# A change to a kernel

A Trainium2 kernel in Tile. Each change is traced through the code before it is run; then its result is given, and at the end why.

## The inputs

From the reference program:

~~~python
D_MODEL = 1024
BATCH = 1
SEQ = 256
DEPTH = 2
N_MIXERS = 2
A_CONFIGS = ((128, 1), (512, 4), (2048, 16))
A_GROUPS = len(A_CONFIGS)
A_HEADS = 16
A_HEAD_DIM = D_MODEL // A_HEADS
A_WIDTH = A_HEADS * A_HEAD_DIM
N_BUCKETS = 32
MAX_DISTANCE = 2048
B_HEADS = 4
B_DK = D_MODEL // 2 // B_HEADS
B_DV = D_MODEL // B_HEADS
B_QK = B_HEADS * B_DK
B_V = B_HEADS * B_DV
B_GATE_RANK = 16
B_TAU = 16.0
B_CHUNK = 64
B_IN = 2 * B_QK + B_V + B_GATE_RANK + B_V
D_FF = 2816
CONV_W = 3
EPS = 1e-6
NEG_INF = -1e30
N_A = (DEPTH + 1) // 2
N_B = DEPTH // 2
kernel_name = "hybrid_dilated_gla_convffn"
_drawn_inputs = setup_inputs
def setup_inputs(seed: int = 0) -> dict:
    key = jax.random.key(seed)
    ks = jax.random.split(key, 24)
    f32 = jnp.float32
    nrm = lambda k, shape, s: jax.random.normal(k, shape, f32) * s
    D = D_MODEL
    return {
        "x": nrm(ks[0], (BATCH, SEQ, D), 1.0),
        "c": nrm(ks[1], (BATCH, D), 1.0),
        "w_in_a": nrm(ks[2], (N_A, D, A_GROUPS * 3 * A_WIDTH), D ** -0.5),
        "w_out_a": nrm(ks[3], (N_A, A_WIDTH, D), A_WIDTH ** -0.5),
        "rel_bias": nrm(ks[4], (N_BUCKETS, A_GROUPS * A_HEADS), 0.5),
        "w_in_b": nrm(ks[5], (N_B, D, B_IN), D ** -0.5),
        "w_gate_b": nrm(ks[6], (N_B, B_GATE_RANK, B_QK), B_GATE_RANK ** -0.5),
        "b_gate_b": nrm(ks[7], (N_B, B_QK), 0.1),
        "gnorm_b": 1.0 + nrm(ks[8], (N_B, B_DV), 0.02),
        "w_out_b": nrm(ks[9], (N_B, B_V, D), B_V ** -0.5),
        "norm_mix": 1.0 + nrm(ks[10], (DEPTH, D), 0.02),
        "norm_ffn": 1.0 + nrm(ks[11], (DEPTH, D), 0.02),
        "w_ada": nrm(ks[12], (DEPTH, D, 6 * D), 0.5 * D ** -0.5),
        "b_ada": nrm(ks[13], (DEPTH, 6 * D), 0.02),
        "w_up": nrm(ks[14], (DEPTH, D, 2 * D_FF), D ** -0.5),
        "conv_w": nrm(ks[15], (DEPTH, CONV_W, 2 * D_FF), CONV_W ** -0.5),
        "conv_b": nrm(ks[16], (DEPTH, 2 * D_FF), 0.02),
        "w_down": nrm(ks[17], (DEPTH, D_FF, D), D_FF ** -0.5),
        "norm_final": 1.0 + nrm(ks[18], (D,), 0.02),
    }
def setup_inputs(seed=0):
    import zlib
    import numpy as np
    out = dict(_drawn_inputs(seed))
    spreads = {}
    factors = {'b_gate_b': 6.001,
     'gnorm_b': 8.0,
     'norm_mix': 6.756,
     'norm_ffn': 6.659,
     'conv_b': 6.834,
     'norm_final': 2.894}
    for name, (base, spread) in spreads.items():
        noise = np.random.default_rng([zlib.crc32(name.encode()), seed]).standard_normal(out[name].shape)
        drawn = base * np.exp(spread * noise) if base else spread * noise
        out[name] = __import__('jax').numpy.asarray(drawn.astype(out[name].dtype))
    for name, factor in factors.items():
        out[name] = (out[name] * factor).astype(out[name].dtype)
    return out
~~~

## The kernel

This version passes the check below. Parts that the changes do not touch are left out, as marked.

~~~python
import math
from contextlib import ExitStack, contextmanager
import numpy as np
import concourse.bass as bass
import concourse.tile as tile
from concourse import mybir
from concourse.masks import make_identity
from concourse._compat import with_exitstack
F32 = mybir.dt.float32
EXP_LN = "natural_log_exp_and_others"
F32R = mybir.dt.float32r
U32 = mybir.dt.uint32
AF = mybir.ActivationFunctionType
ALU = mybir.AluOpType
P = 128
D = 1024
T = 256
KT = D // P
E = 64
NPAIR = 8
NG = 3
FF = 2816
NFF = FF // P
NH_B = 4
CH = 64
EPS = 1e-6
NEG = -1e30
CONFIGS = ((128, 1), (512, 4), (2048, 16))
N_BUCKETS = 32
MAX_DISTANCE = 2048
ROWS = ((0, 512), (2, 128), (1, 128))
NROW = 768
KEYS = T + 2 * CH
C_BADA = 0
C_NMIX = C_BADA + 96
C_NFFN = C_NMIX + 16
C_NFIN = C_NFFN + 16
C_BG = C_NFIN + 8
C_GN = C_BG + 4
C_CW = C_GN + 2
C_CB = C_CW + 2 * 3 * 44
C_END = C_CB + 2 * 44
ADA_ORDER = [x for kt in range(KT) for x in ((0, kt), (1, kt))]
# ... lines 44 to 47 left out
def trunk(ctx: ExitStack, tc: tile.TileContext, I, out):
    nc = tc.nc
    PSUM = bass.MemoryType.PSUM
    const = ctx.enter_context(tc.tile_pool(name="const", bufs=1))
    state = ctx.enter_context(tc.tile_pool(name="state", bufs=1))
    wraw = ctx.enter_context(tc.tile_pool(name="wraw", bufs=4))
    wspl = ctx.enter_context(tc.tile_pool(name="wspl", bufs=3))
    tmp = ctx.enter_context(tc.tile_pool(name="tmp", bufs=3))
    psum = ctx.enter_context(tc.tile_pool(name="psum", bufs=2, space=PSUM))
    dram = ctx.enter_context(tc.tile_pool(name="dram", bufs=1, space=bass.MemoryType.DRAM))
    cycle = iter("pstspsts" * 1000)
    def bank(name="ps", tag=None):
        tag = tag or next(cycle)
        return psum.tile([P, 512], F32, tag=tag, name=name, bufs={"p": 2, "s": 4, "t": 2}[tag])
    mm = nc.tensor.matmul
    def exp_ln_after(last):
        with tc.issue_after(last.ins):
            nc.scalar.preload_act_table_set(EXP_LN)
    c_row = wspl.tile([P, 2048], F32, tag="whi", name="c_row")
    nc.scalar.dma_start(c_row[:1, :D], I["c"])
    x_all = state.tile([P, KT, T], F32, name="x_all")
    x = [x_all[:, kt, :] for kt in range(KT)]
    for i in range(2):
        nc.sync.dma_start(x_all[:, 4 * i : 4 * i + 4, :], I["xR"][:, 4 * i : 4 * i + 4, :])
    small = const.tile([P, C_END], F32, name="small")
    nc.scalar.dma_start(small[:, :C_CW], I["small"][:, :C_CW])
    tab = const.tile([33, 48], F32, name="tab")
    nc.scalar.dma_start(tab[:32, :], I["rel_bias"])
    nc.vector.memset(tab[32:33, :], 1.0)
    oh = wspl.tile([P, 2048], F32, tag="whi", name="oh")
    nc.scalar.dma_start(oh[:33, :NROW], I["onehot"])
    def col(at):
        return small[:, at : at + 1]
    ones_d = const.tile([P, P], F32, name="ones_d")
    nc.vector.memset(ones_d, 1.0 / D)
    eps = const.tile([P, 1], F32, name="eps")
    nc.vector.memset(eps, EPS)
    ident = const.tile([P, P], F32, name="ident")
    make_identity(nc, ident)
    one_b = const.tile([P, 32], F32, name="one_b")
    def scale_terms(sub):
        at = C_BADA + 24 * sub + 8
        b = small[:, at : at + 96].rearrange("p (l k) -> p l k", l=2)[:, :, 0:KT]
        g = small[:, (C_NMIX, C_NFFN)[sub] :][:, 0:16].rearrange("p (l k) -> p l k", l=2)
        return nc.vector.scalar_tensor_tensor(one_b[:, 16 * sub : 16 * sub + 16].rearrange("p (l k) -> p l k", l=2), b, 1.0, g,
                                              op0=ALU.add, op1=ALU.mult)
    c_bc = const.tile([P, D], F32, name="c_bc")
    for n in range(2):
        ps = bank("cb", "t")
        last_c = mm(ps, ones_d[:1, :], c_row[:1, 512 * n : 512 * n + 512], start=True, stop=True)
        silu = nc.scalar.activation(c_bc[:, 512 * n : 512 * n + 512], ps, AF.Silu, scale=float(D))
    mod = {}
    def ada_chunk(l, n, dmas=1):
        raw = wraw.tile([P, 2048], F32, tag="raw", name="ada_raw")
        for i in range(dmas):
            c = slice(2048 * i // dmas, 2048 * (i + 1) // dmas)
            nc.sync.dma_start(raw[:, c], I["w_ada"][l, n][:, c])
        for s in range(2):
            piece, kt = ADA_ORDER[2 * n + s]
            dot = tmp.tile([P, 1], F32, tag="dot", name="dot", bufs=4)
            w = raw[:, D * s : D * s + D]
            nc.vector.tensor_tensor_reduce(
                w, w, c_bc, op0=ALU.mult, op1=ALU.add, scale=1.0, scalar=0.0, accum_out=dot,
            )
            m = state.tile([P, 1], F32, tag=f"mod{l}{piece}{kt}", name="mod")
            b = col(C_BADA + 48 * l + 8 * piece + kt)
            if piece in (1, 4):
                g = col((C_NMIX if piece == 1 else C_NFFN) + 8 * l + kt)
                b1 = (16 if piece == 4 else 0) + 8 * l + kt
                last = nc.scalar.activation(m, dot, AF.Identity, scale=g, bias=one_b[:, b1 : b1 + 1])
            else:
                last = nc.scalar.activation(m, dot, AF.Identity, bias=b)
            mod[l, piece, kt] = m
        return last
    last_load, copied, last_lo = [None], [None], [None]
    def split(src, n, dmas=1, after=((), ()), late=(), low=()):
        raw = wraw.tile([P, 2048], F32, tag="raw", name="raw")
        for i in range(dmas):
            c = slice(n * i // dmas, n * (i + 1) // dmas)
            last_load[0] = nc.sync.dma_start(raw[:, c], src[:, c])
        hi = wspl.tile([P, 2048], F32R, tag="whi", name="whi")
        lo = wspl.tile([P, 2048], F32R, tag="wlo", name="wlo")
        for i in range(0, n, n // 2):
            c = slice(i, i + n // 2)
            with behind(*after[i > 0]):
                copied[0] = nc.scalar.copy(hi[:, c], raw[:, c])
        for i in range(0, n, n // 2):
            c = slice(i, i + n // 2)
            with behind(*(late if i else low)):
                last_lo[0] = nc.vector.tensor_tensor(lo[:, c], raw[:, c], hi[:, c].bitcast(F32), op=ALU.subtract)
        return hi, lo
    def mm3(ps, a, b, start, stop):
        mm(ps, a[0], b[0], start=start, stop=False)
        mm(ps, a[0], b[1], start=False, stop=False)
        return mm(ps, a[1], b[0], start=False, stop=stop)
    def hpart(name, dt, n=KT):
        return [state.tile([P, T], dt, tag=f"{name}{k}", name=name) for k in range(n)]
    norm_ops = []
    def rstd_of(squares, n=D, tag=None):
        ps = bank("ms", tag)
        for i, sq in enumerate(squares):
            a = mm(ps[:, :T], ones_d, sq, start=(i == 0), stop=(i == len(squares) - 1))
        ln = tmp.tile([P, T], F32, tag="ln", name="ln", bufs=2)
        nc.scalar.activation(ln, ps[:, :T], AF.Ln, bias=eps[:, 0:1], scale=D / n)
        r = tmp.tile([P, T], F32, tag="rstd", name="rstd", bufs=2)
        norm_ops[:] = a, nc.scalar.activation(r, ln, AF.Exp, scale=-0.5)
        return r
    sums = {}
    def add_square(kt):
        sq = tmp.tile([P, T], F32, tag="sq", name="sq")
        i = nc.scalar.activation(sq, x[kt], AF.Square)
        def add(part, other):
            acc = tmp.tile([P, T], F32, tag="sqacc", name="sqacc")
            last_sum[:] = [(nc.gpsimd if kt < 3 else nc.vector).tensor_tensor(acc, sums[part], other, op=ALU.add)]
            sums[part] = acc
        part = 2 if kt < 3 else kt // 7
        if kt in (0, 3, 7):
            sums[part] = sq
        else:
            add(part, sq)
        if kt == 5:
            add(0, sums[2])
            sixth[1:] = last_sum
        if kt < 6:
            squared[0] = i
    def shift(pool, columns):
        pad = pool.tile([P, columns], F32, tag=f"pad{len(pads)}", name="pad")
        pads.append(pad)
# ... lines 176 to 179 left out
    def by_residue(ap):
        return ap.rearrange("p (i r) -> p r i", r=4)
    def in_order(ap):
        return ap.rearrange("p (r i) -> p i r", r=4)
    def grouped(ap):
        return ap.rearrange("p (r i) -> p r i", r=4)
    def as_tokens(ap):
        return ap.rearrange("p (i r) -> p i r", r=4)
# ... lines 188 to 190 left out
    def behind(*those):
        with ExitStack() as st:
            for i in those:
                st.enter_context(tc.issue_after(i.ins))
            yield
    def normed(l, sub, r, kt):
        xr = tmp.tile([P, T], F32, tag="xr", name="xr")
        a, sh = mod[l, 3 * sub + 1, kt], mod[l, 3 * sub, kt]
        nc.vector.scalar_tensor_tensor(xr, x[kt], a[:, 0:1], r, op0=ALU.mult, op1=ALU.mult)
        hi, lo = h_hi[kt][:, :], h_lo[kt][:, :]
        i = nc.scalar.activation(hi, xr, AF.Identity, bias=sh[:, 0:1])
        j = nc.vector.scalar_tensor_tensor(
            lo, xr, sh[:, 0:1], hi.bitcast(F32), op0=ALU.add, op1=ALU.subtract
        )
        chain[kt] = chain[7] = i, j
        return h_hi[kt], h_lo[kt]
    def keep_warm(n):
        ps = bank("warm")
        for i in range(n):
            mm(ps[:, :P], ones_d, ones_d, start=True, stop=True)
    early_x = [state.tile([P, T + 16], F32, tag=f"ex{k}", name="early_x") for k in range(KT)]
    last_x, last_sum = [None, None], []
    def shift_columns(l, sub):
        with behind(*chain[7]):
            for kt in range(KT):
                nc.scalar.copy(early_x[kt][:, T : T + 1], mod[l, 3 * sub, kt])
    sixth = [None]
    def scale(l, sub, kt):
        i = nc.scalar.mul(early_x[kt][:, 0:T], x[kt], mod[l, 3 * sub + 1, kt][:, 0:1])
        if kt == 5:
            sixth[:1] = [i]
    def load_early(src):
        early = wraw.tile([P, 2048], F32, tag="raw", name="raw")
        nc.sync.dma_start(early[:, 0 : KT * P], src[:, 0 : KT * P])
        return early
    def all_normed(l, sub, tag, early):
        ps = bank("early", tag)
        def products(tiles):
            for kt in tiles:
                mm(ps[:, 0 : T + 1], early[:, P * kt : P * kt + P], early_x[kt][:, 0 : T + 1],
                   start=(kt == 0), stop=(kt == KT - 1))
        products(range(2))
        r = rstd_of([sums[0], sums[1]], tag="p")
        with behind(norm_ops[0]):
            products(range(2, KT))
        def whole(out):
            dot = tmp.tile([P, 1], F32, tag="dot", name="dot", bufs=4)
            nc.scalar.copy(dot, ps[:, T : T + 1])
            nc.vector.tensor_tensor(out, ps[:, 0:T], r, op=ALU.mult)
            nc.scalar.activation(out, out, AF.Identity, bias=dot[:, 0:1])
            return out
        return [normed(l, sub, r, kt) for kt in range(KT)], whole
    def residual(l, sub, kt, ps):
        g = mod[l, 3 * sub + 2, kt]
        with behind(*(last_sum if kt == 7 else ())):
            i = last_x[kt // 7] = nc.vector.scalar_tensor_tensor(x[kt], ps, g[:, 0:1], x[kt], op0=ALU.mult, op1=ALU.add)
        if kt < 6:
            squared[1] = i
    def parts(w, at, n=P):
        return w[0][:, at : at + n], w[1][:, at : at + n]
    rows_d = dram.tile([16, NROW], F32, name="rows_d")
    at_pool = tc.tile_pool(name="att", bufs=2)
    att = at_pool.__enter__()
    shift(att, 24)
    rows = att.tile([16, NROW], F32, tag="pt", name="rows")
    def load_bias(u):
        r, both = rows_d[:, :], []
        for hh in range(2):
            b = att.tile([P, KEYS + 2], F32, tag=f"bias{hh}", name="bias")
            at = r.offset + (2 * u + hh) * NROW
            for odd in range(2):
                own = slice(CH * odd, CH * odd + CH)
                nc.sync.dma_start(b[own, 2 * CH :], bass.AP(r.tensor, at + odd, [[4, CH], [1, T + 2]]))
                nc.sync.dma_start(b[own, 0 : 2 * CH].rearrange("p (g x) -> p g x", g=2),
                                  bass.AP(r.tensor, at + 512, [[1, CH], [P, 2], [1, CH]]))
            both.append(b[:, :])
        return both
    sq = wspl.tile([P, 2048], F32, tag="wlo", name="sq").rearrange("p (k t) -> p k t", k=KT)
    with behind(last_c):
        keep_warm(4)
    nc.vector.tensor_tensor(sq[:, 0:4, :], x_all[:, 0:4, :], x_all[:, 0:4, :], op=ALU.mult)
    with behind(silu):
        for i in (4, 6):
            last_sq = nc.scalar.activation(sq[:, i : i + 2, :], x_all[:, i : i + 2, :], AF.Square)
    for n in (0, 4):
        for m in (2, 1):
            last_add = nc.vector.tensor_tensor(sq[:, n : n + m, :], sq[:, n : n + m, :], sq[:, n + m : n + 2 * m, :], op=ALU.add)
        if n == 0:
            with behind(last_add):
                last_add = scale_terms(0)
    exp_ln_after(last_sq)
    r = rstd_of([sq[:, 0, :], sq[:, 4, :]])
    rows_ps, at = [], 0
    with behind(norm_ops[0]):
        keep_warm(3)
        for i, (g, n) in enumerate(ROWS):
            c = slice(at, at + n)
            ps = bank("rows", "tts"[i])[:16, 0:n]
            rows_ps.append((ps, c))
            mm(ps, tab[:, 16 * g : 16 * g + 16], oh[:33, c], start=True, stop=True)
            at += n
    first = norm_ops[1], last_add
    w0, h = [], []
    for kt in range(KT):
        with behind(*first):
            term = ada_chunk(0, kt, dmas=1 if kt else 2)
        h.append(normed(0, 0, r, kt))
        if kt:
            w0.append(split(I["w0"][kt], 15 * P))
        else:
            with behind(chain[0][1]):
                w0.append(split(I["w0"][kt], 15 * P, 2, after=((term,), (chain[0][0],))))
            with behind(copied[0]):
                for ps, c in rows_ps:
                    nc.scalar.copy(rows[:, c], ps)
            first = (last_lo[0],)
        if kt == 1:
            scale_terms(1)
    with tc.issue_after(last_load[0].ins):
        nc.sync.dma_start(rows_d, rows)
# ... lines 311 to 313 left out
    def next_ada():
        if rest:
            ada_chunk(*rest.pop(0))
    heads = [slice(E * hh, E * hh + E) for hh in range(2)]
    def scores(q, k):
        s = [bank("s", "s") for _ in range(4)]
        for h in range(2):
            n = T + 2 * h
            for i, (a, b) in enumerate(((0, 0), (1, 0), (0, 1))):
                for hh, e in enumerate(heads):
                    last = mm(s[2 * h + hh][:, 0:n], q[0][a][e, P * h : P * h + P], k[0][b][e, 0:n], start=(i == 0), stop=(i == 2))
        own_keys = [(h, g, hh, odd) for h in range(2) for g in (1, 2) for hh, odd in ((0, 0), (1, 1), (0, 1), (1, 0))]
        with behind(last):
            for h, g, hh, odd in own_keys:
                at = T + 2 * h + CH * (g - 1)
                e, to = heads[hh], slice(CH * odd, CH * odd + CH)
                own = slice(P * h + CH * odd, P * h + CH * odd + CH)
                last = mm(s[2 * h + hh][to, at : at + CH], q[g][e, own], k[g][e, own], start=True, stop=True)
        return s, last
    def probabilities(s, bias):
        m = tmp.tile([P, 16], F32, tag="m", name="m")
        normed_p = []
        prob = [att.tile([P, KEYS + 2], F32, tag="prob", name="prob", bufs=6) for _ in range(4)]
        for i in range(4):
            h, b = i // 2, bias[i % 2]
            n = KEYS + 2 * h
            back = bass.AP(b.tensor, b.offset + n - 1, [b.ap[0], [-1, n]])
            nc.vector.tensor_tensor_reduce(
                prob[i][:, 0:n], s[i][:, 0:n], back,
                op0=ALU.add, op1=ALU.max, scale=1.0, scalar=-3e38, accum_out=m[:, i : i + 1],
            )
        for h in range(2):
            rs, n = slice(2 * h, 2 * h + 2), KEYS + 2 * h
            nc.vector.tensor_scalar(m[:, 4:8][:, rs], m[:, 0:4][:, rs], -1.0, None, op0=ALU.mult)
            for i in (2 * h, 2 * h + 1):
                c = prob[i][:, 0:n]
                nc.scalar.activation(c, c, AF.Exp, bias=m[:, 4 + i : 5 + i], accum_out=m[:, 8 + i : 9 + i])
            nc.vector.reciprocal(m[:, 12:16][:, rs], m[:, 8:12][:, rs])
            for i in (2 * h, 2 * h + 1):
                f = m[:, 12 + i : 13 + i]
                pn = att.tile([P, KEYS], F32, tag="pn", name="pn", bufs=4)
                nc.vector.tensor_scalar(grouped(pn[:, 0:T]), by_residue(prob[i][:, 0:T]), f, None, op0=ALU.mult)
                nc.vector.tensor_scalar(pn[:, T:KEYS], prob[i][:, T + 2 * h : n], f, None, op0=ALU.mult)
                normed_p.append(pn)
        return normed_p, att.tile([P, 4, KEYS], F32, tag="pt", name="pt")
    def turn(tiles, normed_p, pt):
        for i in tiles:
            t = bank("t", "t")
            for j in range(3):
                c = slice(P * j, P * j + P)
                last = nc.tensor.transpose(t[:, c], normed_p[i][:, c], ident)
            (nc.vector.tensor_copy if i % 2 else nc.scalar.copy)(pt[:, i, :], t[:, 0:KEYS])
        return last
    def outputs(u, v, pt):
        po = bank("po", "t")
        for n in range(2):
            for hh, e in ((1, heads[1]), (0, heads[0])):
                mm(po[e, :T].rearrange("p (a b) -> p a b", a=2), v[n][:, e], pt[:, hh::2, P * n : P * n + P], start=(n == 0), stop=False)
        for r in range(4):
            for hh, e in enumerate(heads):
                at = P * (r % 2) + P + E * hh
                last = mm(po[e, CH * r : CH * r + CH], v[r // 2][:, at : at + E],
                   pt[:, r // 2 * 2 + hh, T + CH * (r % 2) : T + CH * (r % 2) + CH], start=False, stop=(r == 3))
        hi = att.tile([P, T], F32R, tag=f"ohi{u}", name="ohi", bufs=1)
        lo = att.tile([P, T], F32R, tag=f"olo{u}", name="olo", bufs=1)
        src, hv, lv = in_order(po[:, :T]), as_tokens(hi), as_tokens(lo)
        nc.scalar.copy(hv, src)
        nc.vector.tensor_tensor(lv, src, hv.bitcast(F32), op=ALU.subtract)
        o_hi.append(hi)
        o_lo.append(lo)
        return last
    last_q = [None]
    def evacuate(q, k, g, pq, pk):
        if g:
            last_q[0] = nc.scalar.mul(q[g], pq, 0.125)
            return nc.vector.tensor_copy(k[g], pk)
        qh, ql = q[0]
        nc.scalar.mul(qh, pq, 0.125)
        nc.vector.scalar_tensor_tensor(ql, pq, 0.125, qh.bitcast(F32), op0=ALU.mult, op1=ALU.subtract)
        pk = in_order(pk)
        kh, kl = (as_tokens(z[:, 0:T]) for z in k[0])
        nc.scalar.copy(kh, pk)
        return nc.vector.tensor_tensor(kl, pk, kh.bitcast(F32), op=ALU.subtract)
    def by_group(v, pv):
        copy = nc.scalar.copy
        top, low = slice(0, CH), slice(CH, P)
        copy(v[top, 0 : 2 * P], pv[top, 0 : 2 * P])
        copy(v[low, :].rearrange("p (g x) -> p g x", g=3)[:, ::2, :], pv[low, 0 : 3 * P].rearrange("p (g x) -> p g x", g=3)[:, ::2, :])
        copy(v[low, P : 2 * P], pv[top, 2 * P : 3 * P])
        copy(v[top, 2 * P : 3 * P], pv[low, P : 2 * P])
    def new_qk():
        q = [[att.tile([P, T], F32R, tag=f"q0{i}", name="q") for i in range(2)]]
        k = [[att.tile([P, T + 2], F32R, tag=f"k0{i}", name="k") for i in range(2)]]
        for z in k[0]:
            nc.gpsimd.memset(z[:, T:].bitcast(F32), 0.0)
        for g in (1, 2):
            q.append(att.tile([P, T], F32, tag=f"q{g}", name="q"))
            k.append(att.tile([P, T], F32, tag=f"k{g}", name="k"))
        return q, k
    def values(u, half, pv):
        with behind(*chain[7]):
            w = split(I["wv"][u - 1, half], 1536)
        for k4 in range(4):
            kt = 4 * half + k4
            wv = parts(w, 384 * k4, 384)
            for t in range(2):
                ht = [y[:, P * t : P * t + P] for y in h[kt]]
                end = mm3(pv[t][:, :384], ht, wv, kt == 0, kt == KT - 1)
        return end
    def queries(u, g, q, k, tag="p", after=()):
        w = split(I["wqk"][u - 2, g], 2048, after=(after, after))
        pqk = bank("pqk", tag)
        pq, pk = pqk[:, :T], pqk[:, T:]
        for kt in range(KT):
            s, e = kt == 0, kt == KT - 1
            mm3(pq, parts(w, 2 * P * kt), h[kt], s, False)
            end = mm3(pk, parts(w, 2 * P * kt + P), h[kt], False, e)
            if kt == 3:
                middle = end
        with behind(evacuate(q, k, g, pq, pk)):
            next_ada()
        return middle, end
    def by_groups(pv):
        v = [att.tile([P, NG * P], F32, tag=f"v{t}", name="v") for t in range(2)]
        for n in range(2):
            by_group(v[n], pv[n])
        return v
    def bias_of(u):
        with tc.issue_after(last_load[0].ins):
            return load_bias(u)
    b0 = [bank("pqk", tg) for tg in "ssspp"]
    pqk0 = [b[:, T * i : T * i + T] for b in b0[:3] for i in range(2)]
    pv = b0[3:]
    b1 = [bank("pqk", tg) for tg in "stt"]
    pqk1 = [b[:, T * i : T * i + T] for b in b1 for i in range(2)]
    for kt in range(KT):
        s, e = kt == 0, kt == KT - 1
        for i in range(2 * NG):
            mm3(pqk0[i], parts(w0[kt], P * i), h[kt], s and i % 2 == 0, e and i % 2 == 1)
        wv = parts(w0[kt], 6 * P, NG * P)
        for t in range(2):
            ht = [y[:, P * t : P * t + P] for y in h[kt]]
            mm3(pv[t][:, : NG * P], ht, wv, s, e)
        for i in range(2 * NG):
            mm3(pqk1[i], parts(w0[kt], 9 * P + P * i), h[kt], s and i % 2 == 0, e and i % 2 == 1)
    qk0, qk1 = new_qk(), new_qk()
    v = by_groups(pv)
    for qk, pqk, g in ((qk0, pqk0, 0), (qk1, pqk1, 0), (qk0, pqk0, 1), (qk0, pqk0, 2), (qk1, pqk1, 1), (qk1, pqk1, 2)):
        evacuate(*qk, g, pqk[2 * g], pqk[2 * g + 1])
    pv = [bank("pv", "p") for _ in range(2)]
    end = values(1, 0, pv)
    bias = bias_of(0)
    with behind(end):
        s, last = scores(*qk0)
    with behind(last):
        values(1, 1, pv)
    v0, v = v, by_groups(pv)
    before = probabilities(s, bias)
    qk = new_qk()
    with behind(last):
        end = queries(2, 0, *qk, tag="t", after=last_q)
    bias = bias_of(1)
    with behind(end[1]):
        turn((0, 1), *before)
        s, last = scores(*qk1)
    with behind(last):
        turn((2, 3), *before)
        outputs(0, v0, before[1])
    before = probabilities(s, bias)
    for u in range(2, NPAIR):
        if u > 2:
            bias = bias_of(u)
            qk = new_qk()
            with behind(last):
                queries(u, 0, *qk)
        middle, end = queries(u, 1, *qk)
        if u == 2:
            bias = bias_of(u)
            with tc.issue_after(last_load[0].ins):
                nc.sync.dma_start(x_all, I["xT"])
        with behind(middle):
            turn((0, 1), *before)
        with behind(end):
            turned = turn((2, 3), *before)
        queries(u, 2, *qk)
        pv = [bank("pv", "p") for _ in range(2)]
        end = values(u, 0, pv)
        if u < NPAIR - 1:
            end = values(u, 1, pv)
        with behind(end, turned):
            s, last = scores(*qk)
        with behind(last):
            last = outputs(u - 1, v, before[1])
        if u == NPAIR - 1:
            with behind(last):
                values(u, 1, pv)
        v = by_groups(pv)
        before = probabilities(s, bias)
    def between(n, kt):
        if (n, kt) == (0, 3):
            turn((0, 1), *before)
        elif (n, kt) == (0, 6):
            turn((2, 3), *before)
        elif (n, kt) == (1, 3):
            outputs(NPAIR - 1, v, before[1])
    def project(src, o_of, l, sub, between=None):
        ends = []
        shift_columns(l, 1)
        def tile_of(n):
            ps = [bank("py", ("sppt" if between else "ppst")[n])] * 2
            if n == 3:
                ps[1] = bank("py", "s")
            return split(src[n], 2048), ps
        def products(n, w, ps, order):
            for kt, i in order:
                with behind(*(ends[n - 2 :][:1] if (n, kt) == (2, 2) else ())):
                    e = mm3(ps[i][:, T * i : T * i + T], parts(w, 2 * P * kt + P * i), o_of(kt),
                            kt == 0 and (n == 3 or i == 0), kt == KT - 1 and (n == 3 or i == 1))
                if between and i == 1 and n < 2:
                    with behind(e):
                        between(n, kt)
            return e
        def leave(n, ps):
            for i in range(2):
                residual(l, sub, 2 * n + i, ps[i][:, T * i : T * i + T])
                add_square(2 * n + i)
                scale(l, 1, 2 * n + i)
        order = [(kt, i) for kt in range(KT) for i in range(2)]
        first = []
        if between:
            first = [tile_of(n) for n in range(2)]
            for n in range(2):
                products(n, *first[n], order[:-2])
        for n in range(4):
            w, ps = first[n] if n < len(first) else tile_of(n)
            if n == 3:
                order.sort(key=lambda x: x[1])
            ends.append(products(n, w, ps, order[-2:] if n < len(first) else order))
            if n == 3:
                early = load_early(I["w_up"][l, 0])
# ... lines 554 to 560 left out
    def ffn(l, early):
# ... lines 562 to 565 left out
        with tc.tile_pool(name=f"ffn{l}", bufs=2) as pool:
            shift(pool, 16)
            g_hi = [pool.tile([P, T], F32R, tag=f"ghi{i}", name="ghi", bufs=1) for i in range(NFF)]
            g_lo = [pool.tile([P, T], F32R, tag=f"glo{i}", name="glo", bufs=1) for i in range(NFF)]
            shift(pool, 8)
            level = {kt: [pool.tile([P, T], F32R, tag=f"lv{kt}{s}", name="lv", bufs=1) for s in range(2)] for kt in (6, 7)}
            for i in range(NFF):
# ... lines 573 to 577 left out
                if i == 0:
# ... lines 579 to 584 left out
                    with behind(*chain[5]):
                        pu = [whole(pool.tile([P, T], F32, tag="u", name="u")), pab[:, :T]]
# ... lines 587 to 598 left out
                for s in range(2):
                    f = i + NFF * s
                    cw = [col(C_CW + 132 * l + 44 * j + f) for j in range(3)]
                    r = pool.tile([P, T], F32, tag=f"r{s}", name="r")
# ... lines 603 to 609 left out
                sa = pool.tile([P, T], F32, tag="sa", name="sa")
                silu = nc.scalar.activation(sa, ab[0], AF.Silu)
                g32 = pool.tile([P, T], F32, tag="g32", name="g32")
# ... lines 613 to 643 left out
    gl_pool = tc.tile_pool(name="gla", bufs=1)
    gla = gl_pool.__enter__()
    def gt(shape, name, dt=F32, bufs=1, tag=None):
        return gla.tile(shape, dt, tag=tag or name, name=name, bufs=bufs)
# ... lines 648 to 652 left out
    PARTS = ((0, 1), (1, NH_B - 1))
# ... lines 654 to 665 left out
    def log_gates():
        with behind(*chain[5]):
            w_gl = split(I["w_glr"], 7 * 16 + P)
        ps = bank("glr", "t")
        for kt in range(KT):
            mm3(ps[:, :T], parts(w_gl, 16 * kt), h[kt], kt == 0, kt == KT - 1)
        glr = gt([16, T], "glr")
        glr_copy.append(nc.vector.tensor_copy(glr, ps[:16, :T]))
        shift(gla, 8)
        return [gates_of(*part, glr) for part in PARTS]
    def gates_of(first, n, glr):
        def new(name, tag, columns=n * T):
            return gt([P, columns], name, tag=f"{tag}{min(first, 1)}")
# ... lines 679 to 687 left out
        nc.scalar.activation(ea, ea, AF.Exp, scale=-1.0)
        nc.scalar.activation(ea, ea, AF.Ln, bias=1.0)
# ... lines 690 to 694 left out
        last = cs3[:, :, CH - 1 : CH]
# ... lines 696 to 699 left out
        nc.scalar.activation(e_d, dl, AF.Exp, scale=1.0 / 16)
        nc.scalar.activation(e_q, cs, AF.Exp, scale=-1.0 / 16)
        nc.scalar.activation(e_k, cs, AF.Exp, scale=1.0 / 16)
# ... lines 703 to 705 left out
    pv = [[bank("pv", tg) for _ in range(2)] for tg in "ps"]
# ... lines 707 to 742 left out
        part = min(hd, 1)
# ... lines 744 to 750 left out
        ps = bank("kdt", "t")
# ... lines 752 to 781 left out
    def output(hd, *state):
        normed_output(hd, products(hd, *state))
# ... lines 784 to 796 left out
    def normed_output(hd, po, after=()):
        sq = gt([P, 2 * T], "osq", bufs=1)
        nc.scalar.activation(sq, po, AF.Square)
        acc = gt([P, T], "oacc", bufs=1)
        nc.vector.tensor_tensor(acc, sq[:, 0:T], sq[:, T : 2 * T], op=ALU.add)
        with behind(*after):
            rr = rstd_of([acc], 256, "s")
        on = gt([P, 2, T], f"on{hd}")
        for et in range(2):
            nc.vector.scalar_tensor_tensor(on[:, et, :], po[:, T * et : T * et + T], col(C_GN + et), rr,
                                           op0=ALU.mult, op1=ALU.mult)
        o_n.append(on)
    r_g = []
    def level_tiles():
        tiles = []
        for tag in ("A0", "B0", "C0", "cs0"):
            tiles.append(gt([P, T], "lv", F32R, tag=tag))
            with behind(turned_keys[0]):
                nc.scalar.copy(tiles[-1], h[len(tiles) // 3][1 - len(tiles) % 2])
        return tiles[0:2], tiles[2:4]
# ... lines 817 to 820 left out
        for kt in range(KT):
# ... lines 822 to 868 left out
    ps = bank("ms")
    nc.vector.tensor_scalar(x[7], x[7], col(C_NFIN + 7), None, op0=ALU.mult)
    def turned(tiles):
        for kt in tiles:
            for t, own in enumerate(halves):
                i = nc.tensor.transpose(y_ps[t][kt // 4][:, P * (kt % 4) : P * (kt % 4) + P], x[kt][:, own], ident)
        return i
    def mean_square(parts):
        for part in parts:
            for t, own in enumerate(halves):
                i = mm(ps[:, 2 * t : 2 * t + 2], sums[part][:, own], ones_d[:, 0:2], start=(part == t == 0), stop=(part == t == 1))
        return i
    with behind(last_pd[0]):
        last = mean_square([0])
    with behind(last):
        last = turned(range(2))
    with behind(last):
        last = mean_square([1])
    with behind(last):
        turned(range(2, KT))
    ln = tmp.tile([P, 4], F32, tag="m", name="ln")
    nc.scalar.activation(ln, ps[:, 0:4], AF.Ln, bias=eps[:, 0:1])
    r = tmp.tile([P, 4], F32, tag="m", name="rstd")
    nc.scalar.activation(r, ln, AF.Exp, scale=-0.5)
    y = wspl.tile([P, 2048], F32, tag="whi", name="y")
    for half in range(2):
        for t, own in enumerate(halves):
            c = slice(512 * half, 512 * half + 512)
            d = y[:, D * t : D * t + D][:, c]
            if t:
                nc.vector.tensor_scalar(d, y_ps[t][half], r[:, 2:3], None, op0=ALU.mult)
            else:
                nc.scalar.mul(d, y_ps[t][half], r[:, 0:1])
            (nc.sync if t or not half else nc.scalar).dma_start(out[own, c], d)
def _bias_onehot():
    oh = np.zeros((33, NROW), np.float32)
    exact = N_BUCKETS // 2
    at = 0
    for g, size in ROWS:
        window, dilation = CONFIGS[g]
        dist = np.arange(512) - 255 if g == 0 else 4 * (np.arange(P) - 63)
        n = np.maximum(dist, exact).astype(np.float32)
        large = exact + (
            np.log(n / np.float32(exact)) / np.float32(math.log(MAX_DISTANCE / exact)) * np.float32(N_BUCKETS - exact)
        ).astype(np.int32)
        bucket = np.where(dist < exact, dist, np.minimum(large, N_BUCKETS - 1))
        ok = (dist >= 0) & (dist <= window) & (dist % dilation == 0) & (dist < T)
        for j in range(size):
            oh[bucket[j] if ok[j] else 32, at + j] = 1.0 if ok[j] else NEG
        at += size
    return oh
def _laid_out(a):
    A = {}
    def vec(v):
        return v.reshape(-1, P).T
    A["c"] = a["c"]
    A["small"] = np.concatenate(
        [vec(a[n]) for n in ("b_ada", "norm_mix", "norm_ffn", "norm_final", "b_gate_b", "gnorm_b", "conv_w", "conv_b")],
        axis=1,
    )
    xT = a["x"][0].T.reshape(KT, P, T).transpose(1, 0, 2)
    A["xT"], A["xR"] = xT, xT.reshape(P, KT, T // 4, 4).swapaxes(2, 3).reshape(P, KT, T)
    wa = a["w_ada"].reshape(2, D, 6, KT, P)
    wa = np.stack([wa[:, :, p, k, :] for p, k in ADA_ORDER], axis=1)
    A["w_ada"] = wa.reshape(2, 24, 2, D, P).transpose(0, 1, 4, 2, 3).reshape(2, 24, P, 2 * D)
    A["rel_bias"] = a["rel_bias"]
    A["onehot"] = _bias_onehot()
    w = a["w_in_a"][0].reshape(KT, P, NG, 3, NPAIR, P)
    qk = w[:, :, :, 0:2]
    A["w0"] = np.concatenate(
        [
            qk[:, :, :, :, 0].reshape(KT, P, 6 * P),
            w[:, :, :, 2, 0].reshape(KT, P, 3 * P),
            qk[:, :, :, :, 1].reshape(KT, P, 6 * P),
        ],
        axis=2,
    )
    A["wqk"] = qk[:, :, :, :, 2:].transpose(4, 2, 1, 0, 3, 5).reshape(6, NG, P, 2048)
    A["wv"] = w[:, :, :, 2, 1:].reshape(2, 4, P, NG, 7, P).transpose(4, 0, 2, 1, 3, 5).reshape(7, 2, P, 1536)
    def pairs(w):
        n = w.shape[1] // 256
        return w.reshape(KT, P, n, 256).transpose(2, 1, 0, 3).reshape(n, P, 2048)
    A["w_out_a"] = pairs(a["w_out_a"][0])
    A["w_out_b"] = pairs(a["w_out_b"][0])
    wu = a["w_up"].reshape(2, KT, P, 2, NFF, P)
    A["w_up"] = wu.transpose(0, 4, 2, 1, 3, 5).reshape(2, NFF, P, 2048).copy()
    A["w_up"][:, 0] = wu[..., 0, :].transpose(0, 2, 3, 1, 4).reshape(2, P, 2048)
    wd = a["w_down"].reshape(2, 2, 11, P, KT, P)
    A["w_down"] = wd.transpose(0, 4, 1, 3, 2, 5).reshape(2, KT, 2, P, 11 * P)
    wb = a["w_in_b"][0]
    wqk = wb[:, 0:1024].reshape(KT, P, 2, NH_B, P)
    A["w_qk_b"] = wqk.transpose(3, 1, 0, 2, 4).reshape(NH_B, P, 2048).copy()
    A["w_qk_b"][0] = wqk[:, :, :, 0].transpose(1, 2, 0, 3).reshape(P, 2048)
    A["w_v_b"] = wb[:, 1024:2048].reshape(4, 2, P, D).transpose(0, 2, 1, 3).reshape(4, P, 2 * D)
    A["w_glr"] = wb[:, 2048:2064].reshape(KT, P, 16).transpose(1, 0, 2).reshape(P, KT * 16)
    A["w_glr"] = np.pad(A["w_glr"], ((0, 0), (0, P - 16)))
    A["w_r_b"] = pairs(wb[:, 2064:])
    A["w_gate"] = a["w_gate_b"][0]
    s, t = np.arange(P)[:, None], np.arange(P)[None, :]
    A["causal"] = np.stack([(s // CH == t // CH) & (s <= t)] * 2, axis=1).astype(np.float32)
    return {k: np.ascontiguousarray(v) for k, v in A.items()}
def build(arrays):
    import concourse.bacc as bacc
    nc = bacc.Bacc("TRN2", target_bir_lowering=False, num_devices=1, dynamic_dma_scratch_size=4096)
    I = {
        k: nc.dram_tensor(f"in_{k}", v.shape, mybir.dt.from_np(v.dtype), kind="ExternalInput").ap()
        for k, v in arrays.items()
    }
    out = nc.dram_tensor("out_y", (T, D), F32, kind="ExternalOutput").ap()
    with tile.TileContext(nc, schedule_with_timeline_sim=True) as tc:
        trunk(tc, I, out)
    return nc
def kernel(**inputs):
    from concourse.bass_utils import run_bass_kernel_spmd
    arrays = _laid_out({k: np.asarray(v) for k, v in inputs.items()})
    nc = build(arrays)
    r = run_bass_kernel_spmd(nc, [{f"in_{k}": v for k, v in arrays.items()}], core_ids=[0])
    y = r.results[0]["out_y"]
    return np.ascontiguousarray(y.reshape(1, T, D))
~~~

## The check

Each version is built for the chip and then run in the instruction-level simulator with its race detector on. The run must end, and the outputs must be finite and agree with the reference within bounds. A version can fail by a data race, a semaphore race, a deadlock, NaN or inf, wrong values, a read of memory that it has not written, or a refusal by the build. The simulator fills memory that was never written with NaN and refuses most reads of bytes that still belong to an earlier tile. Tile gives a tile its slot at its first write; tiles of one tag take their slots in the order in which the code first writes them, while other ready work may be reordered; a deadlock over slots is found when the kernel is built.

## Change 1, to the kernel above

~~~diff
--- before.py
+++ after.py
@@ -65,6 +65,8 @@
             nc.scalar.preload_act_table_set(EXP_LN)
     c_row = wspl.tile([P, 2048], F32, tag="whi", name="c_row")
     nc.scalar.dma_start(c_row[:1, :D], I["c"])
+    c_col = const.tile([P, 2 * KT], F32, name="c_col")
+    nc.scalar.dma_start(c_col, I["c_col"])
     x_all = state.tile([P, KT, T], F32, name="x_all")
     x = [x_all[:, kt, :] for kt in range(KT)]
     for i in range(2):
@@ -91,24 +93,39 @@
         g = small[:, (C_NMIX, C_NFFN)[sub] :][:, 0:16].rearrange("p (l k) -> p l k", l=2)
         return nc.vector.scalar_tensor_tensor(one_b[:, 16 * sub : 16 * sub + 16].rearrange("p (l k) -> p l k", l=2), b, 1.0, g,
                                               op0=ALU.add, op1=ALU.mult)
+    def keep_warm(n):
+        ps = bank("warm")
+        for i in range(n):
+            mm(ps[:, :P], ones_d, ones_d, start=True, stop=True)
+    keep_warm(4)
     c_bc = const.tile([P, D], F32, name="c_bc")
     for n in range(2):
         ps = bank("cb", "t")
         last_c = mm(ps, ones_d[:1, :], c_row[:1, 512 * n : 512 * n + 512], start=True, stop=True)
         silu = nc.scalar.activation(c_bc[:, 512 * n : 512 * n + 512], ps, AF.Silu, scale=float(D))
+    silu_c = const.tile([P, 2 * KT], F32, name="silu_c")
+    silu = nc.scalar.activation(silu_c, c_col, AF.Silu)
     mod = {}
     def ada_chunk(l, n, dmas=1):
         raw = wraw.tile([P, 2048], F32, tag="raw", name="ada_raw")
         for i in range(dmas):
             c = slice(2048 * i // dmas, 2048 * (i + 1) // dmas)
             nc.sync.dma_start(raw[:, c], I["w_ada"][l, n][:, c])
+        if (l, n) == (0, 0):
+            ps = bank("mod", "t")
+            for i in range(2 * KT):
+                mm(ps[:, 2 * (i % 2) : 2 * (i % 2) + 2], raw[:, P * i : P * i + P], silu_c[:, i // 2 * 2 : i // 2 * 2 + 2],
+                   start=(i == 0), stop=(i == 2 * KT - 1))
         for s in range(2):
             piece, kt = ADA_ORDER[2 * n + s]
-            dot = tmp.tile([P, 1], F32, tag="dot", name="dot", bufs=4)
-            w = raw[:, D * s : D * s + D]
-            nc.vector.tensor_tensor_reduce(
-                w, w, c_bc, op0=ALU.mult, op1=ALU.add, scale=1.0, scalar=0.0, accum_out=dot,
-            )
+            if (l, n) == (0, 0):
+                dot = ps[:, 2 * s : 2 * s + 1]
+            else:
+                dot = tmp.tile([P, 1], F32, tag="dot", name="dot", bufs=4)
+                w = raw[:, D * s : D * s + D]
+                nc.vector.tensor_tensor_reduce(
+                    w, w, c_bc, op0=ALU.mult, op1=ALU.add, scale=1.0, scalar=0.0, accum_out=dot,
+                )
             m = state.tile([P, 1], F32, tag=f"mod{l}{piece}{kt}", name="mod")
             b = col(C_BADA + 48 * l + 8 * piece + kt)
             if piece in (1, 4):
@@ -204,10 +221,6 @@
         )
         chain[kt] = chain[7] = i, j
         return h_hi[kt], h_lo[kt]
-    def keep_warm(n):
-        ps = bank("warm")
-        for i in range(n):
-            mm(ps[:, :P], ones_d, ones_d, start=True, stop=True)
     early_x = [state.tile([P, T + 16], F32, tag=f"ex{k}", name="early_x") for k in range(KT)]
     last_x, last_sum = [None, None], []
     def shift_columns(l, sub):
@@ -272,14 +285,12 @@
     with behind(silu):
         for i in (4, 6):
             last_sq = nc.scalar.activation(sq[:, i : i + 2, :], x_all[:, i : i + 2, :], AF.Square)
-    for n in (0, 4):
-        for m in (2, 1):
-            last_add = nc.vector.tensor_tensor(sq[:, n : n + m, :], sq[:, n : n + m, :], sq[:, n + m : n + 2 * m, :], op=ALU.add)
-        if n == 0:
-            with behind(last_add):
-                last_add = scale_terms(0)
+    for m in (2, 1):
+        last_add = nc.vector.tensor_tensor(sq[:, 0:m, :], sq[:, 0:m, :], sq[:, m : 2 * m, :], op=ALU.add)
+    with behind(last_add):
+        scale_terms(0)
     exp_ln_after(last_sq)
-    r = rstd_of([sq[:, 0, :], sq[:, 4, :]])
+    r = rstd_of([sq[:, i, :] for i in (0, 4, 5, 6, 7)])
     rows_ps, at = [], 0
     with behind(norm_ops[0]):
         keep_warm(3)
@@ -289,11 +300,11 @@
             rows_ps.append((ps, c))
             mm(ps, tab[:, 16 * g : 16 * g + 16], oh[:33, c], start=True, stop=True)
             at += n
-    first = norm_ops[1], last_add
+    first = norm_ops[1:]
     w0, h = [], []
     for kt in range(KT):
         with behind(*first):
-            term = ada_chunk(0, kt, dmas=1 if kt else 2)
+            term = ada_chunk(0, kt, dmas=2 if kt < 2 else 1)
         h.append(normed(0, 0, r, kt))
         if kt:
             w0.append(split(I["w0"][kt], 15 * P))
@@ -358,7 +369,7 @@
         return normed_p, att.tile([P, 4, KEYS], F32, tag="pt", name="pt")
     def turn(tiles, normed_p, pt):
         for i in tiles:
-            t = bank("t", "t")
+            t = bank("t", "ttss"[i])
             for j in range(3):
                 c = slice(P * j, P * j + P)
                 last = nc.tensor.transpose(t[:, c], normed_p[i][:, c], ident)
@@ -394,8 +405,7 @@
         kh, kl = (as_tokens(z[:, 0:T]) for z in k[0])
         nc.scalar.copy(kh, pk)
         return nc.vector.tensor_tensor(kl, pk, kh.bitcast(F32), op=ALU.subtract)
-    def by_group(v, pv):
-        copy = nc.scalar.copy
+    def by_group(v, pv, copy):
         top, low = slice(0, CH), slice(CH, P)
         copy(v[top, 0 : 2 * P], pv[top, 0 : 2 * P])
         copy(v[low, :].rearrange("p (g x) -> p g x", g=3)[:, ::2, :], pv[low, 0 : 3 * P].rearrange("p (g x) -> p g x", g=3)[:, ::2, :])
@@ -433,10 +443,10 @@
         with behind(evacuate(q, k, g, pq, pk)):
             next_ada()
         return middle, end
-    def by_groups(pv):
+    def by_groups(pv, other=nc.scalar.copy):
         v = [att.tile([P, NG * P], F32, tag=f"v{t}", name="v") for t in range(2)]
         for n in range(2):
-            by_group(v[n], pv[n])
+            by_group(v[n], pv[n], (nc.scalar.copy, other)[n])
         return v
     def bias_of(u):
         with tc.issue_after(last_load[0].ins):
@@ -447,17 +457,17 @@
     b1 = [bank("pqk", tg) for tg in "stt"]
     pqk1 = [b[:, T * i : T * i + T] for b in b1 for i in range(2)]
     for kt in range(KT):
-        s, e = kt == 0, kt == KT - 1
-        for i in range(2 * NG):
-            mm3(pqk0[i], parts(w0[kt], P * i), h[kt], s and i % 2 == 0, e and i % 2 == 1)
-        wv = parts(w0[kt], 6 * P, NG * P)
-        for t in range(2):
-            ht = [y[:, P * t : P * t + P] for y in h[kt]]
-            mm3(pv[t][:, : NG * P], ht, wv, s, e)
-        for i in range(2 * NG):
-            mm3(pqk1[i], parts(w0[kt], 9 * P + P * i), h[kt], s and i % 2 == 0, e and i % 2 == 1)
+        whi, wlo = w0[kt]
+        hhi, hlo = h[kt]
+        for part, (w, y) in enumerate(((whi, hhi), (whi, hlo), (wlo, hhi))):
+            s, e = part == kt == 0, part == 2 and kt == KT - 1
+            for t in range(2):
+                mm(pv[t][:, : NG * P], y[:, P * t : P * t + P], w[:, 6 * P : 9 * P], start=s, stop=e)
+            for at, ps in ((0, pqk0), (9 * P, pqk1)):
+                for i in range(2 * NG):
+                    mm(ps[i], w[:, at + P * i : at + P * i + P], y, start=s and i % 2 == 0, stop=e and i % 2 == 1)
     qk0, qk1 = new_qk(), new_qk()
-    v = by_groups(pv)
+    v = by_groups(pv, nc.vector.tensor_copy)
     for qk, pqk, g in ((qk0, pqk0, 0), (qk1, pqk1, 0), (qk0, pqk0, 1), (qk0, pqk0, 2), (qk1, pqk1, 1), (qk1, pqk1, 2)):
         evacuate(*qk, g, pqk[2 * g], pqk[2 * g + 1])
     pv = [bank("pv", "p") for _ in range(2)]
@@ -472,21 +482,17 @@
     qk = new_qk()
     with behind(last):
         end = queries(2, 0, *qk, tag="t", after=last_q)
-    bias = bias_of(1)
+    bias1 = bias_of(1)
     with behind(end[1]):
-        turn((0, 1), *before)
         s, last = scores(*qk1)
-    with behind(last):
-        turn((2, 3), *before)
-        outputs(0, v0, before[1])
-    before = probabilities(s, bias)
     for u in range(2, NPAIR):
         if u > 2:
             bias = bias_of(u)
             qk = new_qk()
             with behind(last):
                 queries(u, 0, *qk)
-        middle, end = queries(u, 1, *qk)
+        with behind(last):
+            middle, end = queries(u, 1, *qk)
         if u == 2:
             bias = bias_of(u)
             with tc.issue_after(last_load[0].ins):
@@ -495,9 +501,18 @@
             turn((0, 1), *before)
         with behind(end):
             turned = turn((2, 3), *before)
-        queries(u, 2, *qk)
+        if u == 2:
+            turned_pt, before = before[1], probabilities(s, bias1)
+        middle, end = queries(u, 2, *qk)
+        if u == 2:
+            with behind(end):
+                outputs(0, v0, turned_pt)
+                turn((0, 1), *before)
         pv = [bank("pv", "p") for _ in range(2)]
         end = values(u, 0, pv)
+        if u == 2:
+            with behind(end):
+                turned = turn((2, 3), *before)
         if u < NPAIR - 1:
             end = values(u, 1, pv)
         with behind(end, turned):
@@ -931,6 +946,8 @@
     wa = a["w_ada"].reshape(2, D, 6, KT, P)
     wa = np.stack([wa[:, :, p, k, :] for p, k in ADA_ORDER], axis=1)
     A["w_ada"] = wa.reshape(2, 24, 2, D, P).transpose(0, 1, 4, 2, 3).reshape(2, 24, P, 2 * D)
+    A["w_ada"][0, 0] = wa[0, :2].reshape(2, KT, P, P).transpose(2, 1, 0, 3).reshape(P, 2 * D)
+    A["c_col"] = np.repeat(vec(a["c"]), 2, axis=1)
     A["rel_bias"] = a["rel_bias"]
     A["onehot"] = _bias_onehot()
     w = a["w_in_a"][0].reshape(KT, P, NG, 3, NPAIR, P)
~~~

### Trace

1. The hunks, in order.
- Hunk 1: new `c_col` [128, 16] in `const`, loaded on the ScalarE queue.
- Hunk 2: `keep_warm` is defined earlier and called; new `silu_c`; for `(l, n) == (0, 0)` the dots come from 16 matmuls into a new PSUM tile `bank("mod", "t")`.
- Hunk 3: removes the old definition of `keep_warm`.
- Hunk 4: the squares in slots 4 to 7 are no longer added on VectorE; `rstd_of` gets five operands; `scale_terms(0)` no longer sets `last_add`.
- Hunk 5: `first = norm_ops[1:]`, and `dmas=2` for kt 0 and 1.
- Hunk 6: `turn` takes tags "ttss".
- Hunks 7 and 8: `by_group` takes a copy function.
- Hunk 9: the first products run part by part.
- Hunks 10 and 11: `turn`, `outputs` and `probabilities` for pairs 0 and 1 move into the u == 2 trip.
- Hunk 12: host layout of `w_ada[0, 0]` and `c_col`.

2. `c_col` and its host array. `vec(a["c"])` turns [1, 1024] into [128, 8], with column kt holding c[128·kt + p]. `np.repeat(..., 2, axis=1)` gives [128, 16], equal to the tile, so columns 2kt and 2kt+1 are the same value. `silu_c` reads it after the DMA under that name. This closes.

3. Layout of the first chunk. `wa[0, :2]` is [2, 1024, 128]. It is reshaped to [2, 8, 128, 128] and transposed by (2, 1, 0, 3) to [p, kt, piece, col]. Block i of 128 columns is therefore kt = i // 2, piece = i % 2.
- Trip i = 0 writes columns 0:2 from `silu_c[:, 0:2]`.
- Trip i = 1 writes columns 2:4 from the same pair.
- Trip 8 uses kt 4 and `silu_c[:, 8:10]`.
- Trip 15 uses `silu_c[:, 14:16]`, writes 2:4 and stops.

`ADA_ORDER[0:2]` is (0, 0), (1, 0), which matches pieces 0 and 1.

4. Do the two interleaved sums share one clear safely? Only i = 0 has `start`. The Trainium skill's page on PSUM states that a first matmul clears the written bits of the whole bank, and that a later one without the flag overwrites where the bit is clear. Columns 2:4 are overwritten at i = 1 and accumulated from i = 3. The columns are disjoint, so the values are right. ScalarE may read `ps[:, 0:1]` and `ps[:, 2:3]` as fp32 from PSUM.

5. `keep_warm(4)` in hunk 2 runs after the `memset` of `ones_d`, so its reads are written. The later `with behind(last_c): keep_warm(4)` lies outside every hunk and stays. One more tag is drawn from "pstspsts". The untagged draws become: first warm p, second warm s, "ms" t, `keep_warm(3)` s. Without the change they were warm p, "ms" s, `keep_warm(3)` t.

6. The tag "t" has `bufs` 2. Its tiles in code order up to the first trip of the kt loop are:
- `cb` n = 0 and `cb` n = 1, read by the Silu activations;
- `ms`, read by the Ln activation;
- rows 0 and rows 1, since `bank("rows", "tts"[i])` gives t, t, s;
- `mod`, new, in `ada_chunk(0, 0)`.

The first four allocations can progress: rows 0 takes the slot of `cb` n = 1 after its Silu, and rows 1 takes the slot of `ms` after Ln. Both are independent of the modulation. After rows 1, both "t" slots hold rows tiles.

7. When can `mod` be first written? It needs rows 0 released. The reader of rows 0 is the only thing left to finish:
`with behind(copied[0]): for ps, c in rows_ps: nc.scalar.copy(rows[:, c], ps)`.
That copy is on ScalarE and carries an edge to `copied[0]`, also on ScalarE. What precedes `copied[0]`? It is the second half of the `hi` copy in the split of `I["w0"][0]`, called with `after=((term,), (chain[0][0],))`, so the half with i > 0 sits under `behind(chain[0][0])`.

8. `chain[0][0]` is set in `normed(0, 0, r, 0)` as `i = nc.scalar.activation(hi, xr, AF.Identity, bias=sh[:, 0:1])`, with `sh = mod[0, 0, 0]`. `xr` also needs `mod[0, 1, 0]`. Those are written by `last = nc.scalar.activation(m, dot, ...)`, where `dot = ps[:, 2 * s : 2 * s + 1]` now lies in the new `mod` bank. The bank is filled by the matmuls that wait for the slot.
The chain closes: `mod` matmul, then release of rows 0, then the rows 0 copy, then `copied[0]`, then `chain[0][0]`, then `mod[0, 0, 0]`, then the `mod` matmul.

9. Can any schedule escape? Could `mod` be written before rows 0 and rows 1? Tiles of one tag are first written in the order in which the code writes them, and the rows matmuls are traced before the kt loop. Could the copies of rows 0 move ahead? The edge to `copied[0]` is explicit and on the same engine. Could rows 1 be released first? Its copy is in the same block behind the same instruction. Does the changed tag of "ms" matter? With "ms" on s instead, rows 0 and rows 1 would still be the last two t tiles before `mod`. In the version before, `dot` was an SBUF tile of tag "dot", so no t slot was needed until `b1`, after the rows copies. The cycle is new and holds on every schedule.

10. Hunks 4 and 5. `sq` slots 4 to 7 are written by the two Square activations and each is a [128, 256] operand; slot 0 holds the sum of slots 0 to 3 after m = 2 and m = 1. The five matmuls sum all eight. `norm_ops[1:]` is a one-element list holding the Exp. These hold.

11. Hunk 9. For kt 0, part 0, `start` is true for each `pv` bank and for even i; odd i lands in the other half of a bank whose bits were cleared. The last trip stops with part 2 at kt 7. The three products hi·hi, hi·lo, lo·hi are the same as `mm3`. This closes.

12. Hunks 6, 7, 8, 10, 11. The VectorE copies in `by_group` read PSUM fp32 and write SBUF, which is legal. In the u == 2 trip, `turned_pt` keeps pair 0's `pt` while `before` takes pair 1, and `prob` has 6 buffers with pair 0's four already consumed by its normalisations. `v0` is pair 0's and `v` pair 1's, as `outputs` expects. The middle parts of `project` and other functions are left out; no verdict rests on them.

13. The weighing. Arithmetic, layout and operand legality hold in the printed lines. The new PSUM tile of tag "t" needs a slot that only the copy of rows 0 can free, and that copy is ordered behind work that needs the new tile. This is a certain cycle over slots, found when the kernel is built, before any value is computed. The forecast is a deadlock.

Verdict before the run: it deadlocks (chance of passing: 4 in 100).

### Result

The version deadlocked.

~~~text
DeadlockException: Deadlock detected!
Tile k_916 (needed by I-918, InstMemset from kernel.py::418) is waiting for a slot of tag 'k00' of pool 'att' (bufs=2); all of that tag's slots are held by k_722, k_732.
Tile k_917 (needed by I-919, InstMemset from kernel.py::418) is waiting for a slot of tag 'k01' of pool 'att' (bufs=2); all of that tag's slots are held by k_723, k_733.
Tile ada_raw_242 (needed by I-243, InstDMACopy from kernel.py::113) is waiting for a slot of tag 'raw' of pool 'wraw' (bufs=4); all of that tag's slots are held by ada_raw_178, ada_raw_218, raw_206, raw_233.
Tile mod_181 (needed by I-182, InstMatmult from kernel.py::117) is waiting for a slot of tag 't' of pool 'psum' (bufs=2); all of that tag's slots are held by rows_172, rows_174.
If the tiles on a line above must be live at the same time, raise bufs= for their tag or give some of them another tag.
  line 1001, in kernel: nc = build(arrays)
  line 995, in build: with tile.TileContext(nc, schedule_with_timeline_sim=True) as tc:
~~~

## Trying a fix

Steps 6 to 8 found it: `mod_181`, awaited by matmul I-182, is refused tag 't' because `rows_172` and `rows_174` hold both slots. The tile needs another tag; "p" holds only finished warm tiles there. The extra untagged `keep_warm(4)` also rotates every later drawn tag.

~~~diff
--- before.py
+++ after.py
@@ -94,9 +94,9 @@
         return nc.vector.scalar_tensor_tensor(one_b[:, 16 * sub : 16 * sub + 16].rearrange("p (l k) -> p l k", l=2), b, 1.0, g,
                                               op0=ALU.add, op1=ALU.mult)
-    def keep_warm(n):
-        ps = bank("warm")
+    def keep_warm(n, tag=None):
+        ps = bank("warm", tag)
         for i in range(n):
             mm(ps[:, :P], ones_d, ones_d, start=True, stop=True)
-    keep_warm(4)
+    keep_warm(4, "p")
     c_bc = const.tile([P, D], F32, name="c_bc")
     for n in range(2):
@@ -113,5 +113,5 @@
             nc.sync.dma_start(raw[:, c], I["w_ada"][l, n][:, c])
         if (l, n) == (0, 0):
-            ps = bank("mod", "t")
+            ps = bank("mod", "p")
             for i in range(2 * KT):
                 mm(ps[:, 2 * (i % 2) : 2 * (i % 2) + 2], raw[:, P * i : P * i + P], silu_c[:, i // 2 * 2 : i // 2 * 2 + 2],
~~~

Tag "p" then gives slots to two warm tiles and `mod`, all finished before `b0` needs both. The explicit tag keeps later draws in the order of the version that passed. No PSUM is added. The moved `turn` and `outputs` calls close over slots: pair 1's reductions free "s" without pair 0's turns. What may remain hidden is the space for `c_col` and `silu_c`, or a fault in left-out lines. Chance of passing: 85 in 100.

The patched version passed the check.

The passing run confirms that `mod` on "p" breaks the ring over slots, and that the moved `turn` and `outputs` calls and the new tiles build and run in the simulator; the patched version was not run on a chip. The patch cures the fault and gives up no part of the change. The explicit tag for the first `keep_warm(4)` was not tested alone, so its need is not proven.

## Why change 1 failed

The rule is the stated one: tiles of one tag are first written in code order, so a tile cannot get a slot when all the slots of its tag are held by earlier tiles whose release depends on its own result. `with behind(copied[0])` makes the release of the row tiles depend on the first modulation. In the earlier kernel `dot` was an SBUF tile of its own tag, so no `t` slot was asked for between the rows and `b1`.

On a chip. The build stops while the instructions are being ordered, so no program exists and nothing reaches a chip.

The trace in hindsight. The right cause was reached in steps 6 to 9. There are three small slips. Step 1 says of hunks 10 and 11 that `turn`, `outputs` and `probabilities` move for pairs 0 and 1; the `probabilities` call of pair 0 stays before the loop, and the `turn` and `outputs` calls of pair 1 were in the u == 2 trip already. In step 6, "The first four allocations can progress" undercounts, since five `t` tiles stand before `mod` (two `cb`, `ms`, two `rows`), and the same sentence goes on to place the fifth. Steps 7 and 13 say that only the copy of rows 0 can free the slot; the copy of rows 1 would free one too, but step 9 had already found both behind the same instruction. Step 12 did not ask whether `turn`'s new `s` tiles, traced before `probabilities(s, bias1)` reads the four score banks, could wait on it; the patched version keeps that order and passed, so it closes no ring. The first build stopped before the findings of steps 10 to 12 could be tested; the pass of the patched version agrees with them.

To carry over. When a change gives a new PSUM tile an existing tag, list that tag's earlier tiles in first-write order and follow what frees the last ones, explicit `behind` edges included. If all the slots of its tag are held and the release of every one of them depends on the new tile's result, the slots deadlock.
